# A change to a kernel

A Trainium2 kernel in Tile for eight cores. Each change is traced through the code before it is run; then its result is given, and at the end why.

## The inputs

From the reference program:

~~~python
D_MODEL = 1024
BATCH = 1
SEQ = 1024
DEPTH = 1
DN_HEADS = 8
DN_DK = 128
DN_DV = 128
DN_CONV = 4
DN_CHUNK = 64
DIL_GROUPS = ((128, 1), (512, 4), (2048, 16))
DIL_HEADS = 4
DIL_DH = 128
ATT_BLOCK = 128
NORM_EPS = 1e-6
N_DIL = len(DIL_GROUPS)
DN_QK_W = DN_HEADS * DN_DK
DN_V_W = DN_HEADS * DN_DV
DIL_W = DIL_HEADS * DIL_DH
PROJ_SIZES = (DN_QK_W, DN_QK_W, DN_V_W, DN_V_W, DN_HEADS, DN_HEADS,
              N_DIL * DIL_W, N_DIL * DIL_W, N_DIL * DIL_W, DIL_W, D_MODEL, D_MODEL)
PROJ_W = sum(PROJ_SIZES)
kernel_name = "hybrid_deltanet_dilated_alibi_block"
_drawn_inputs = setup_float32
def setup_float32(seed: int = 0) -> dict:
    key = jax.random.key(0)
    ks = jax.random.split(key, 12)
    f32 = jnp.float32
    x = jax.random.normal(ks[0], (BATCH, SEQ, D_MODEL), f32)
    norm_w = 1.0 + 0.01 * jax.random.normal(ks[1], (DEPTH, D_MODEL), f32)
    w_in = jax.random.normal(ks[2], (DEPTH, D_MODEL, PROJ_W), f32) * D_MODEL ** -0.5
    conv_w = jax.random.normal(ks[3], (DEPTH, DN_CONV, 2 * DN_QK_W + DN_V_W), f32) * DN_CONV ** -0.5
    a_log = jnp.log(jax.random.uniform(ks[4], (DEPTH, DN_HEADS), f32, 1.0, 16.0))
    dt = jnp.exp(jax.random.uniform(ks[5], (DEPTH, DN_HEADS), f32, np.log(1e-3), np.log(1e-1)))
    dt_bias = dt + jnp.log(-jnp.expm1(-dt))
    dn_norm_w = 1.0 + 0.01 * jax.random.normal(ks[6], (DEPTH, DN_DV), f32)
    w_o_dn = jax.random.normal(ks[7], (DEPTH, DN_V_W, D_MODEL), f32) * DN_V_W ** -0.5
    w_o_dil = jax.random.normal(ks[8], (DEPTH, DIL_W, D_MODEL), f32) * DIL_W ** -0.5
    w_out = jax.random.normal(ks[9], (DEPTH, D_MODEL, D_MODEL), f32) * D_MODEL ** -0.5
    final_norm_w = 1.0 + 0.01 * jax.random.normal(ks[10], (D_MODEL,), f32)
    return {"x": x, "norm_w": norm_w, "w_in": w_in, "conv_w": conv_w, "a_log": a_log,
            "dt_bias": dt_bias, "dn_norm_w": dn_norm_w, "w_o_dn": w_o_dn, "w_o_dil": w_o_dil,
            "w_out": w_out, "final_norm_w": final_norm_w}
def setup_float32(seed=0):
    import zlib
    import numpy as np
    out = dict(_drawn_inputs(seed))
    spreads = {}
    factors = {'norm_w': 8.0, 'dn_norm_w': 8.0, 'final_norm_w': 5.84}
    for name, (base, spread) in spreads.items():
        noise = np.random.default_rng([zlib.crc32(name.encode()), seed]).standard_normal(out[name].shape)
        drawn = base * np.exp(spread * noise) if base else spread * noise
        out[name] = __import__('jax').numpy.asarray(drawn.astype(out[name].dtype))
    for name, factor in factors.items():
        out[name] = (out[name] * factor).astype(out[name].dtype)
    return out
def setup_inputs():
    return {k: jnp.asarray(v).astype(jnp.bfloat16) for k, v in setup_float32(0).items()}
~~~

## The kernel

This version passes the check below. Parts that the changes do not touch are left out, as marked.

~~~python
import numpy as np
import concourse.bass as bass
from concourse import mybir
BF = mybir.dt.bfloat16
F32 = mybir.dt.float32
F16 = mybir.dt.float16
ACTF = mybir.ActivationFunctionType
ALU = mybir.AluOpType
AX = mybir.AxisListType
EPS = 1e-6
C_QA, C_KA, C_VA, C_ZA, C_BA = 0, 1024, 2048, 3072, 4096
C_QB, C_KB, C_VB, C_ZB, C_GA, C_GB = 4112, 5648, 7184, 8720, 9232, 10256
LEVELS = (2, 4, 8, 16, 32, 64)
def input_shard_spec():
    return {}
def _tables():
    import ml_dtypes
    bf = ml_dtypes.bfloat16
    t = np.arange(128)
    ident = np.eye(128, dtype=np.float32)
    minc = (t[:, None] <= t[None, :]).astype(np.float32)
    msx = (t[:, None] > t[None, :]).astype(np.float32)
# ... lines 23 to 32 left out
    for b, m in zip(LEVELS, lv[1:]):
        odd = np.arange(128).reshape(-1, 2, b)[:, 1].reshape(-1)
        cols.append(np.tile(m.T[:, odd], (1, 4)))
    masks = np.concatenate(cols, axis=1).astype(np.uint16)
    BIG = 1e30
    L = np.arange(128)
    d0 = np.zeros((2, 2, 128, 1152), np.float32)
    keys = (np.arange(8)[:, None] * 128 + tok[None, :]).reshape(-1)
    for par in range(2):
        for a in range(2):
# ... lines 43 to 46 left out
            d0[par, a] = np.where((d >= 0) & (d <= 128), d, BIG)
    def g1(lq, lk):
        d = lq[:, None] - lk[None, :]
        return np.where((d >= 0) & (d <= 128), d, BIG)
    def g2(lq, lk):
        d = lq[:, None] - lk[None, :]
        ok = (d >= 0) & (d % 4 == 0) & (d // 4 <= 128)
        return np.where(ok, d // 4, BIG)
# ... lines 55 to 63 left out
def kernel(tc, ins, outs):
# ... lines 65 to 73 left out
    sl_d = nc.inline_tensor(slopes_np, "c_sl")
    pid = nc.partition_id()
    hd = nc.snap(pid // 2)
    par = nc.snap(pid % 2)
    NL = 1 + len(LEVELS)
    import contextlib
    es = contextlib.ExitStack()
    with es:
        const = es.enter_context(tc.sbuf_pool(name="const", bufs=1))
        big = es.enter_context(tc.sbuf_pool(name="big", bufs=1))
        wk = es.enter_context(tc.sbuf_pool(name="wk", bufs=2))
        sm = es.enter_context(tc.sbuf_pool(name="sm", bufs=3))
        psA = es.enter_context(tc.psum_pool(name="psA", bufs=2))
        psB = es.enter_context(tc.psum_pool(name="psB", bufs=3))
        psC = es.enter_context(tc.psum_pool(name="psC", bufs=3))
        def PA(shape, dt=F32):
            return psA.tile(shape, dt, name="pa", tag="pa")
        def PB(shape, dt=F32):
            return psB.tile(shape, dt, name="pb", tag="pb")
        def PC(shape, dt=F32):
            return psC.tile(shape, dt, name="pc", tag="pc")
        xs = big.tile([128, 8, 1024], BF, name="xs", tag="xs")
        sq = const.tile([128, 640], BF, name="sq")
        sqf = const.tile([128, 256], F32, name="sqf")
        mk = const.tile([128, 128 + (NL - 1) * 256], mybir.dt.uint16, name="mk")
        nw8 = const.tile([8, 128], BF, name="nw8")
        def load_x(n):
            nc.sync.dma_start(out=xs[:, n, :], in_=x[n * 128:(n + 1) * 128, :])
        def load_cols(t, col):
            nc.sync.dma_start(out=t, in_=w_in.rearrange("(k p) c -> p k c", p=128)[:, :, col])
        dnww = big.tile([128, 4, 8, 128], BF, name="dnww", tag="dnw")
        wk_a, wv_a, wq_a, wz_a = (dnww[:, i] for i in range(4))
        wba = const.tile([128, 8, 16], BF, name="wba")
        cw = const.tile([128, 3, 4], BF, name="cw")
        hp = const.tile([128, 2], BF, name="hp")
        dnw = const.tile([128, 1], BF, name="dnw_")
        warm = const.tile([128, 1], F32, name="warm")
        nc.vector.memset(warm[:], 0.0)
        nc.scalar.activation(warm[:], warm[:], ACTF.Softplus)
        load_x(0)
        load_x(1)
# ... lines 115 to 117 left out
        for n in range(3, 8):
            load_x(n)
        load_cols(wk_a, bass.ds(C_KA + pid * 128, 128))
        load_cols(wba[:], slice(C_BA, C_BA + 16))
        load_cols(wv_a, bass.ds(C_VA + pid * 128, 128))
        for i in (1, 2, 0):
            nc.sync.dma_start(out=cw[:, i, :], in_=ins["conv_w"][0].rearrange("j c -> c j")[bass.ds(pid * 128 + i * 1024, 128), :])
        nc.sync.dma_start(out=sq[:, 256:640], in_=sq_d[:, 256:640])
        nc.sync.dma_start(out=hp[:, 0:1], in_=ins["a_log"][0:1, bass.ds(pid, 1)].to_broadcast([128, 1]))
        nc.sync.dma_start(out=hp[:, 1:2], in_=ins["dt_bias"][0:1, bass.ds(pid, 1)].to_broadcast([128, 1]))
        nc.sync.dma_start(out=sqf[:], in_=sqf_d[:, :])
        attw = big.tile([128, 10, 8, 128], BF, name="attw", tag="attw")
        for g in range(3):
            if g == 1:
                nc.sync.dma_start(out=mk[:], in_=mk_d[:, :])
            load_cols(attw[:, 3 + g], bass.ds(C_KB + g * 512 + hd * 128, 128))
            load_cols(attw[:, g], bass.ds(C_QB + g * 512 + hd * 128, 128))
        load_cols(wq_a, bass.ds(C_QA + pid * 128, 128))
        for g in range(3):
            load_cols(attw[:, 6 + g], bass.ds(C_VB + g * 512 + hd * 128, 128))
        load_cols(attw[:, 9], bass.ds(C_ZB + hd * 128, 128))
        load_cols(wz_a, bass.ds(C_ZA + pid * 128, 128))
        nc.sync.dma_start(out=dnw[:], in_=ins["dn_norm_w"].rearrange("o c -> c o"))
        wqb, wkb, wvb, wzb = [attw[:, i] for i in range(3)], [attw[:, 3 + i] for i in range(3)], [attw[:, 6 + i] for i in range(3)], attw[:, 9]
        d0 = const.tile([128, 2, 1152], BF, name="d0")
        for a in range(2):
            nc.sync.dma_start(out=d0[:, a, :], in_=d0_d[bass.ds(par, 1), a].rearrange("o p f -> (o p) f"))
        d12 = const.tile([128, 768], BF, name="d12")
        nc.sync.dma_start(out=d12[:], in_=d12_d[:, :])
        slope = const.tile([128, 3], F32, name="slope")
        nc.sync.dma_start(out=slope[:], in_=sl_d[bass.ds(pid, 1)].rearrange("o p f -> (o p) f"))
        wg = [big.tile([128, 8, 1024], BF, name="wga", tag="xs"), big.tile([128, 8, 1024], BF, name="wgb", tag="wgb")]
        for i in range(2):
            for k in range(0, 8, 4):
                nc.sync.dma_start(out=wg[i][:, k:k + 4, :], in_=w_in[k * 128:(k + 4) * 128, C_GA + i * 1024:C_GA + i * 1024 + 1024].rearrange("(k p) c -> p k c", p=128))
        xo = big.tile([128, 1024], BF, name="xo")
        nc.sync.dma_start(out=xo[:], in_=x[bass.ds(pid * 128, 128), :])
        fnw = const.tile([128, 1024], BF, name="fnw")
        nc.sync.dma_start(out=fnw[:], in_=ins["final_norm_w"][:].unsqueeze(0).to_broadcast([128, 1024]))
        perm, ident, minc, msx, negm = (sq[:, i * 128:(i + 1) * 128] for i in range(5))
        negm = negm.unsqueeze(1).to_broadcast([128, 4, 128])
        mincf, permTf = sqf[:, 0:128], sqf[:, 128:256]
        lvm = [mk[:, 0:128].unsqueeze(1).to_broadcast([128, 4, 128])] + [mk[:, 128 + i * 256:384 + i * 256] for i in range(NL - 1)]
        mh = const.tile([128, 16], F32, name="mh")
        nc.gpsimd.memset(mh[:], -0.5)
        wpow = const.tile([128, 1], F32, name="wpow")
        nc.gpsimd.memset(wpow[:], 1.0)
        nc.gpsimd.tensor_tensor(out=wpow[:], in0=wpow[:], in1=mh[:, 0:1], op=ALU.pow)
        ones = const.tile([128, 128], BF, name="ones")
        nc.gpsimd.memset(ones[:], 1.0)
        onesf = const.tile([128, 128], F32, name="onesf")
        nc.gpsimd.memset(onesf[:], 1.0)
        id16 = const.tile([128, 128], F16, name="id16")
        nc.gpsimd.tensor_copy(out=id16[:], in_=ident)
        identb = ident.unsqueeze(1).to_broadcast([128, 4, 128])
        Tb = [big.tile([128, 4, 128], BF, name=f"Tb{hf}") for hf in range(2)]
        Qb = [[big.tile([128, 4, 128], BF, name=f"Qb{hf}_{i}") for i in range(NL - 1)] for hf in range(2)]
        def after(inst, prev):
            tc.add_manual_dep(inst.ins, prev.ins.name, mybir.DependencyInfo(mybir.DependencyClass.NoSync, mybir.DependencyReason.DATA), reason="order")
            return inst
        def rsqrt(dst, src, n):
            return nc.gpsimd.tensor_tensor(out=dst, in0=src, in1=mh[:, 0:n], op=ALU.pow)
        hT = big.tile([128, 8, 1024], F16, name="hT", tag="hT")
        nwf = const.tile([128, 8], F32, name="nwf")
        wz = const.tile([128, 512], BF, name="wz")
        nc.vector.memset(wz[:], 0.0)
        junkA = wk.tile([128, 1024], BF, name="junkA", tag="t2k")
        junkD = wk.tile([128, 1024], BF, name="junkD", tag="t2k")
        ss = const.tile([128, 8], F32, name="ss")
        rs = const.tile([128, 8], F32, name="rs")
        dgn = [big.tile([128, 128], F16, name=f"dgn{n}", tag=f"dgn{n}") for n in range(8)]
        def square(n):
            if n in (1, 3, 5):
                nc.vector.scalar_tensor_tensor(out=junkD[:], in0=xs[:, n, :], scalar=1.0, in1=xs[:, n, :], op0=ALU.mult, op1=ALU.mult, accum_out=ss[:, n:n + 1])
            else:
                nc.scalar.activation(junkA[:], xs[:, n, :], ACTF.Square, accum_out=ss[:, n:n + 1])
        def rstd(qr):
            sl = slice(2 * qr, 2 * qr + 2)
            nc.gpsimd.tensor_scalar(out=rs[:, sl], in0=ss[:, sl], scalar1=1024 * EPS, scalar2=None, op0=ALU.add)
            rsqrt(rs[:, sl], rs[:, sl], 2)
            n = 2 * qr
            nc.gpsimd.tensor_scalar(out=dgn[n][:], in0=perm, scalar1=rs[:, n:n + 1], scalar2=None, op0=ALU.mult)
        def diag(n):
            nc.vector.tensor_scalar(out=dgn[n][:], in0=perm, scalar1=rs[:, n:n + 1], scalar2=None, op0=ALU.mult)
        def turn(qr, j):
            pt = (PB if j % 2 == 0 else PC)([128, 2, 2, 128])
            for k2 in range(2):
                for n in range(2):
                    nc.tensor.matmul(pt[:, k2, n, :], xs[:, 2 * qr + n, (2 * j + k2) * 128:(2 * j + k2 + 1) * 128], dgn[2 * qr + n][:], start=True, stop=True)
            return qr, j, pt
        def evac(qr, j, pt):
            if j % 2:
                for k2 in range(2):
                    k = 2 * j + k2
                    nc.scalar.activation(hT[:, k, qr * 256:(qr + 1) * 256], pt[:, k2].rearrange("p n c -> p (n c)"), ACTF.Copy, scale=nwf[:, k:k + 1])
            else:
                nc.vector.tensor_tensor(out=hT[:, 2 * j:2 * j + 2, qr * 256:(qr + 1) * 256], in0=pt[:].rearrange("p k n c -> p k (n c)"),
                                        in1=nwf[:, 2 * j:2 * j + 2].unsqueeze(2).to_broadcast([128, 2, 256]), op=ALU.mult)
        def idle(n, cols=512):
            for i in range(n):
                nc.tensor.matmul(pw[:, 0:cols], wz[:, 0:128], wz[:, 0:cols], start=True, stop=True)
        wbas = const.tile([128, 8, 2], BF, name="wbas")
        hpf = const.tile([128, 2], F32, name="hpf")
        ea = const.tile([128, 1], F32, name="ea")
        def proj(w, name):
            u = wk.tile([128, 1032], BF, name="u", tag="u")
            nc.gpsimd.memset(u[:, 0:8], 0.0)
            for hf in range(2):
                p = PA([128, 512])
                for k in range(8):
                    nc.tensor.matmul(p[:], w[:, k, :], hT[:, k, hf * 512:(hf + 1) * 512], start=(k == 0), stop=(k == 7))
                nc.scalar.copy(u[:, 8 + hf * 512:520 + hf * 512].rearrange("p (n l c) -> p n l c", n=4, c=4), p[:].rearrange("p (n c l) -> p n l c", n=4, c=4))
            return u
        def conv(u, idx, name):
            s = big.tile([128, 1024], BF, name=f"s_{name}")
            for hf in range(2):
                p = PA([128, 512])
                for i in range(4):
                    o = 5 + i + hf * 512
                    nc.tensor.matmul(p[:], dg[:, idx * 4 + i, :], u[:, o:o + 512], start=(i == 0), stop=(i == 3))
                th = wk.tile([128, 512], BF, name="th")
                nc.scalar.activation(th[:], p[:], ACTF.Tanh)
                nc.vector.scalar_tensor_tensor(out=s[:, hf * 512:(hf + 1) * 512], in0=th[:], scalar=1.0, in1=p[:], op0=ALU.add, op1=ALU.mult)
            return s
        def sumsq(s):
            s2 = wk.tile([128, 1024], BF, name="s2", tag="hx")
            p = PB([128, 8])
            for n in range(8):
                if n % 4 == 0:
                    nc.scalar.activation(s2[:, n * 128:n * 128 + 512], s[:, n * 128:n * 128 + 512], ACTF.Square)
                nc.tensor.matmul(p[:, n:n + 1], s2[:, n * 128:(n + 1) * 128], ones[:, 0:1], start=True, stop=True)
            return p
        def uview(u, hf):
            return u[:, 8 + hf * 512:520 + hf * 512].rearrange("p (n l c) -> p n l c", n=4, c=4)
        def cview(p):
            return p[:].rearrange("p (n c l) -> p n l c", n=4, c=4)
        uk = wk.tile([128, 1032], BF, name="u", tag="u")
        uv = wk.tile([128, 1032], BF, name="u", tag="u")
        kT = big.tile([128, 1024], BF, name="s_k")
        def kconv(hf):
            p = PA([128, 512])
            for i in range(4):
                o = 5 + i + hf * 512
                nc.tensor.matmul(p[:], dg[:, 4 + i, :], uk[:, o:o + 512], start=(i == 0), stop=(i == 3))
            return p, wk.tile([128, 512], BF, name="th")
        def ktanh(c):
            nc.scalar.activation(c[1][:], c[0][:], ACTF.Tanh)
        def ksilu(hf, p, th):
            nc.vector.scalar_tensor_tensor(out=kT[:, hf * 512:(hf + 1) * 512], in0=th[:], scalar=1.0, in1=p[:], op0=ALU.add, op1=ALU.mult)
        bap = const.tile([128, 8], F32, name="bap")
        beta = const.tile([128, 8], F32, name="beta")
        sp = const.tile([128, 8], F32, name="sp")
        nea = const.tile([128, 1], F32, name="nea")
        spb = sp[:].unsqueeze(2).to_broadcast([128, 8, 128])
        msg = big.tile([128, 8, 128], BF, name="msg")
        gam = big.tile([128, 8, 128], BF, name="gam")
        s2 = wk.tile([128, 1024], BF, name="s2", tag="hx")
        ssk = const.tile([128, 8], F32, name="ssk")
        cc_ = const.tile([128, 8], F32, name="cc_")
        NN = big.tile([128, 8, 128], BF, name="NN")
        cwf = const.tile([128, 3, 4], F32, name="cwf")
        dg = const.tile([128, 12, 128], BF, name="dg")
        U = [None, None]
        fills = Tb + Qb[0] + Qb[1]
        def fill(n):
            for t_ in fills[:n]:
                nc.vector.tensor_copy(out=t_[:], in_=identb)
            del fills[:n]
        def gamma_mm(hf):
            sl = slice(hf * 4, hf * 4 + 4)
            p = PB([128, 4, 128])
            nc.tensor.matmul(p[:], minc, msg[:, sl, :], start=True, stop=True)
            return p
        def kscale(hf):
            sl = slice(hf * 4, hf * 4 + 4)
            p = PC([128, 4])
            for n in range(4):
                nc.tensor.matmul(p[:, n:n + 1], s2[:, hf * 512 + n * 128:hf * 512 + (n + 1) * 128], ones[:, 0:1], start=True, stop=True)
            nc.vector.tensor_scalar(out=ssk[:, sl], in0=p[:], scalar1=EPS, scalar2=None, op0=ALU.add)
            rk2 = sm.tile([128, 4], F32, name="rk2")
            nc.vector.reciprocal(rk2[:], ssk[:, sl])
            nc.vector.scalar_tensor_tensor(out=cc_[:, sl], in0=rk2[:], scalar=-1.0, in1=beta[:, sl], op0=ALU.mult, op1=ALU.mult)
        def kk(hf):
            p = PC([128, 4, 128])
            for c in range(4):
                ts = slice((hf * 4 + c) * 128, (hf * 4 + c + 1) * 128)
                nc.tensor.matmul(p[:, c, :], kT[:, ts], kT[:, ts], start=True, stop=True)
            return p
        def tbase(hf, p):
            for c in range(4):
                n = hf * 4 + c
                nc.vector.scalar_tensor_tensor(out=NN[:, n, :], in0=p[:, c, :], scalar=cc_[:, n:n + 1], in1=gam[:, n, :], op0=ALU.mult, op1=ALU.mult)
            nc.vector.copy_predicated(out=Tb[hf][:], mask=lvm[0], data=NN[:, hf * 4:hf * 4 + 4, :])
        def ubase(hf):
            p = PB([128, 4, 128], BF)
            for c in range(4):
                nc.tensor.transpose(p[:, c, :], Tb[hf][:, c, :], ident)
            u = big.tile([128, 4, 128], BF, name=f"U{hf}")
            nc.scalar.copy(u[:], p[:])
            U[hf] = u
        def half(ap, b, par_):
            return ap.rearrange("p c (k e b) -> p (c k) e b", e=2, b=b)[:, :, par_, :]
        def halfc(ap, c, b, par_):
            return ap[:, c, :].rearrange("p (k e b) -> p k e b", e=2, b=b)[:, :, par_, :]
        def level(i, hf, part):
            b = LEVELS[i - 1]
            t, u, q_ = Tb[hf], U[hf], Qb[hf][i - 1]
            sh = dict(k=64 // b, b=b)
            if part == 0:
                p = PB([128, 256])
                for c in range(4):
                    nc.tensor.matmul(p[:, c * 64:(c + 1) * 64].rearrange("p (k b) -> p k b", **sh), NN[:, hf * 4 + c, :], halfc(u, c, b, 1), start=True, stop=True)
                r_ = nc.vector.copy_predicated(out=half(q_[:], b, 1), mask=lvm[i].rearrange("p (k b) -> p k b", b=b), data=p[:].rearrange("p (k b) -> p k b", b=b))
                return r_
            p = PB([128, 256])
            for c in range(4):
                nc.tensor.matmul(p[:, c * 64:(c + 1) * 64].rearrange("p (k b) -> p k b", **sh), t[:, c, :], halfc(q_, c, b, 1), start=True, stop=True)
            nc.scalar.copy(half(u[:], b, 1), p[:].rearrange("p (k b) -> p k b", b=b))
            if i < NL - 1:
                p = PB([128, 256])
                for c in range(4):
                    nc.tensor.matmul(p[:, c * 64:(c + 1) * 64].rearrange("p (k b) -> p k b", **sh), q_[:, c, :], halfc(t, c, b, 0), start=True, stop=True)
                if hf:
                    nc.vector.tensor_copy(out=half(t[:], b, 0), in_=p[:].rearrange("p (k b) -> p k b", b=b))
                else:
                    nc.scalar.copy(half(t[:], b, 0), p[:].rearrange("p (k b) -> p k b", b=b))
        kb0 = big.tile([128, 1024], F16, name="kb0")
        def kbproj(p, hf, ks):
            for k in ks:
                nc.tensor.matmul(p[:], wkb[0][:, k, :], hT[:, k, hf * 512:(hf + 1) * 512], start=(k == 0), stop=(k == 7))
        def vproj(p, hf, ks):
            for k in ks:
                nc.tensor.matmul(p[:], wv_a[:, k, :], hT[:, k, hf * 512:(hf + 1) * 512], start=(k == 0), stop=(k == 7))
        ET = mybir.EngineType
        with tc.manual_schedule(engines={ET.PE, ET.Activation, ET.DVE, ET.Pool}):
            pw = psA.tile([128, 512], F32, name="pw", tag="pa")
# ... lines 354 to 356 left out
            rstd(0)
            square(2)
            idle(2)
            pn = PB([128, 8])
            nc.tensor.matmul(pn[:], nw8[:], ident[0:8, 0:8], start=True, stop=True)
            nc.vector.tensor_scalar(out=nwf[:], in0=pn[:], scalar1=32.0, scalar2=None, op0=ALU.mult)
            diag(1)
            square(3)
            rstd(1)
            square(4)
            pt = []
            for j in range(4):
                pt.append(turn(0, j))
# ... lines 370 to 372 left out
            evac(*pt[0])
            diag(3)
            square(6)
            square(5)
            rstd(2)
            square(7)
            rstd(3)
            nc.gpsimd.memset(uk[:, 0:8], 0.0)
            nc.gpsimd.memset(uv[:, 0:8], 0.0)
            nc.gpsimd.tensor_scalar(out=cwf[:], in0=cw[:], scalar1=0.5, scalar2=None, op0=ALU.mult)
            for i in (4, 5, 6, 7):
                nc.gpsimd.tensor_scalar(out=dg[:, i, :], in0=ident, scalar1=cwf[:, i // 4, i % 4:i % 4 + 1], scalar2=None, op0=ALU.mult)
            evac(*pt[2])
            pt = []
            for j in range(4):
                pt.append(turn(1, j))
                idle(1, 512)
            evac(*pt[0])
            diag(5)
            evac(*pt[2])
            evac(*pt[1])
            evac(*pt[3])
            diag(7)
            nc.vector.tensor_copy(out=wbas[:], in_=wba[:].rearrange("p k (s h) -> p k s h", s=2)[:, :, :, bass.ds(pid, 1)].rearrange("p k s o -> p k (s o)"))
            nc.vector.tensor_copy(out=hpf[:], in_=hp[:])
            pk0 = PA([128, 512])
            for j in range(4):
                evac(*turn(2, j))
                for k in (2 * j, 2 * j + 1):
                    nc.tensor.matmul(pk0[:], wk_a[:, k, :], hT[:, k, 0:512], start=(k == 0), stop=(k == 7))
            nc.scalar.copy(uview(uk, 0), cview(pk0))
            pv0 = PA([128, 512])
            for j in range(4):
                evac(*turn(3, j))
                vproj(pv0, 0, (2 * j, 2 * j + 1))
            pba = PC([128, 8, 2])
            for n in range(8):
                for k in range(8):
                    nc.tensor.matmul(pba[:, n, :], hT[:, k, n * 128:(n + 1) * 128], wbas[:, k, :], start=(k == 0), stop=(k == 7))
            c0 = kconv(0)
            nc.scalar.copy(uview(uv, 0), cview(pv0))
            nc.scalar.activation(sp[:], pba[:, :, 1], ACTF.Softplus, bias=hpf[:, 1:2])
            nc.vector.tensor_copy(out=bap[:], in_=pba[:, :, 0])
            nc.scalar.activation(ea[:], hpf[:, 0:1], ACTF.Exp)
            nc.vector.tensor_scalar(out=nea[:], in0=ea[:], scalar1=-1.0, scalar2=None, op0=ALU.mult)
            pk1 = PA([128, 512])
            for k in range(8):
                nc.tensor.matmul(pk1[:], wk_a[:, k, :], hT[:, k, 512:1024], start=(k == 0), stop=(k == 7))
                if k == 3:
                    pbe = PB([128, 8])
                    nc.tensor.matmul(pbe[:], permTf, bap[:], start=True, stop=True)
            for hf in range(2):
                nc.vector.tensor_tensor(out=msg[:, hf * 4:hf * 4 + 4, :], in0=msx.unsqueeze(1).to_broadcast([128, 4, 128]), in1=spb[:, hf * 4:hf * 4 + 4, :], op=ALU.mult)
            g0 = gamma_mm(0)
            ktanh(c0)
            ksilu(0, *c0)
            fill(2)
            nc.scalar.activation(beta[:], pbe[:], ACTF.Tanh, scale=0.5)
            nc.vector.tensor_scalar(out=beta[:], in0=beta[:], scalar1=0.5, scalar2=0.5, op0=ALU.mult, op1=ALU.add)
            nc.scalar.activation(gam[:, 0:4, :], g0[:], ACTF.Exp, scale=nea[:])
            nc.scalar.activation(s2[:, 0:512], kT[:, 0:512], ACTF.Square)
            nc.scalar.copy(uview(uk, 1), cview(pk1))
            g1 = gamma_mm(1)
            kk0 = kk(0)
            kscale(0)
            c1 = kconv(1)
            ktanh(c1)
            tbase(0, kk0)
            nc.scalar.activation(gam[:, 4:8, :], g1[:], ACTF.Exp, scale=nea[:])
            pv1 = PA([128, 512])
            vproj(pv1, 1, range(0, 4))
            ubase(0)
            ksilu(1, *c1)
            for i in (8, 9, 10, 11):
                nc.vector.tensor_scalar(out=dg[:, i, :], in0=ident, scalar1=cwf[:, i // 4, i % 4:i % 4 + 1], scalar2=None, op0=ALU.mult)
            fill(2)
            nc.scalar.activation(s2[:, 512:1024], kT[:, 512:1024], ACTF.Square)
            vproj(pv1, 1, range(4, 8))
            kk1 = kk(1)
            kscale(1)
            level(1, 0, 0)
            fill(10)
            tbase(1, kk1)
            nc.scalar.copy(uview(uv, 1), cview(pv1))
            pkb = PA([128, 512])
            kbproj(pkb, 0, range(0, 4))
            level(1, 0, 1)
            ubase(1)
            kbproj(pkb, 0, range(4, 8))
            nc.scalar.copy(kb0[:, 0:512], pkb[:])
            level(1, 1, 0)
            last = level(2, 0, 0)
        for i in range(1, NL):
            for hf in range(2):
                if i + hf > 2:
                    level(i, hf, 0)
                if i + hf > 1:
                    level(i, hf, 1)
        rk = const.tile([128, 8], F32, name="rk")
        rsqrt(rk[:], ssk[:], 8)
        br = const.tile([128, 8], F32, name="br")
        after(nc.vector.tensor_tensor(out=br[:], in0=beta[:], in1=rk[:], op=ALU.mult), last)
        vT = conv(uv, 2, "v")
        vb = big.tile([128, 8, 128], BF, name="vb", tag="msg")
        pv = PB([128, 8, 128], BF)
        for n in range(8):
            nc.tensor.transpose(pv[:, n, :], vT[:, n * 128:(n + 1) * 128], ident)
        nc.vector.tensor_tensor(out=vb[:], in0=pv[:], in1=br[:].unsqueeze(2).to_broadcast([128, 8, 128]), op=ALU.mult)
        hTp = big.tile([128, 8, 2, 256], F16, name="hTp")
        for k in range(8):
            nc.gpsimd.tensor_copy(out=hTp[:, k].rearrange("p a (n l) -> p n a l", n=8), in_=hT[:, k].rearrange("p (n a q l) -> p q n a l", n=8, a=2, q=2)[:, bass.ds(par, 1)].rearrange("p q n a l -> p (q n) a l"))
        for i in (0, 1, 2, 3):
            nc.gpsimd.tensor_scalar(out=dg[:, i, :], in0=ident, scalar1=cwf[:, i // 4, i % 4:i % 4 + 1], scalar2=None, op0=ALU.mult)
        qb, kb, vv = [], [], []
        for g_ in range(3):
            p = PA([128, 512])
            for k in range(8):
                nc.tensor.matmul(p[:], wqb[g_][:, k, :], hTp[:, k].rearrange("p a l -> p (a l)"), start=(k == 0), stop=(k == 7))
            t = big.tile([128, 2, 256], F16, name=f"qb{g_}")
            nc.scalar.activation(t[:].rearrange("p a l -> p (a l)"), p[:], ACTF.Copy, scale=128 ** -0.5)
            qb.append(t)
            if g_ == 0:
                t = kb0
                p = PA([128, 512])
                kbproj(p, 1, range(8))
                nc.scalar.copy(t[:, 512:1024], p[:])
            else:
                p = PA([128, 512])
                for k in range(8):
                    nc.tensor.matmul(p[:], wkb[g_][:, k, :], hTp[:, k].rearrange("p a l -> p (a l)"), start=(k == 0), stop=(k == 7))
                t = big.tile([128, 2, 256], F16, name=f"kb{g_}")
                nc.scalar.copy(t[:].rearrange("p a l -> p (a l)"), p[:])
            kb.append(t)
        def scores(a, B):
            q0, q1, q2 = (qb[i][:, a, B * 128:(B + 1) * 128] for i in range(3))
            n0, nk = (512, 128) if B == 0 else (640, 256)
            W = n0 + 2 * nk
            ks = 0 if B == 0 else 384
            s = wk.tile([128, 1152], F32, name="s")
            pieces = [(q0, kb[0][:, ks:ks + 512], d0[:, a, B * 512:B * 512 + 512], 0, 512, 0)]
            if B:
                pieces.append((q0, kb[0][:, ks + 512:ks + 640], d0[:, a, 1024:1152], 512, 128, 0))
            o1 = 0 if B == 0 else 128
            pieces.append((q1, kb[1][:, a, 0:nk], d12[:, o1:o1 + nk], n0, nk, 1))
            pieces.append((q2, kb[2][:, a, 0:nk], d12[:, 384 + o1:384 + o1 + nk], n0 + nk, nk, 2))
            for qq, kk, dd, off, wd, g_ in pieces:
                p = PC([128, 512])
                nc.tensor.matmul(p[:, 0:wd], qq, kk, start=True, stop=True)
                nc.vector.scalar_tensor_tensor(out=s[:, off:off + wd], in0=dd, scalar=slope[:, g_:g_ + 1], in1=p[:, 0:wd], op0=ALU.mult, op1=ALU.add)
            nm = sm.tile([128, 1], F32, name="nm")
            nc.vector.tensor_reduce(out=nm[:], in_=s[:, 0:W], axis=AX.X, op=ALU.max, negate=True)
            pr = wk.tile([128, 1152], F16, name="pr", tag="hx")
            den = sm.tile([128, 1], F32, name="den")
            nc.scalar.activation(pr[:, 0:W], s[:, 0:W], ACTF.Exp, bias=nm[:], accum_out=den[:])
            rd = sm.tile([128, 1], F32, name="rd")
            nc.vector.reciprocal(rd[:], den[:])
            return W, ks, n0, nk, pr, rd
        def values():
            t = big.tile([128, 8, 128], BF, name="vb0")
            for hf in range(2):
                p = PA([128, 4, 128])
                for c in range(4):
                    n = hf * 4 + c
                    for k in range(8):
                        nc.tensor.matmul(p[:, c, :], hT[:, k, n * 128:(n + 1) * 128], wvb[0][:, k, :], start=(k == 0), stop=(k == 7))
                nc.vector.tensor_copy(out=t[:, hf * 4:hf * 4 + 4, :], in_=p[:])
            vv.append(t)
            for g_ in (1, 2):
                p = PA([128, 4, 128])
                for c in range(4):
                    for k in range(8):
                        nc.tensor.matmul(p[:, c, :], hTp[:, k, c // 2, (c % 2) * 128:(c % 2 + 1) * 128], wvb[g_][:, k, :], start=(k == 0), stop=(k == 7))
                t = big.tile([128, 4, 128], BF, name=f"vb{g_}")
                nc.vector.tensor_copy(out=t[:], in_=p[:])
                vv.append(t)
            zb = big.tile([128, 4, 128], BF, name="zb")
            p = PA([128, 4, 128])
            for c in range(4):
                for k in range(8):
                    nc.tensor.matmul(p[:, c, :], hTp[:, k, c // 2, (c % 2) * 128:(c % 2 + 1) * 128], wzb[:, k, :], start=(k == 0), stop=(k == 7))
            th = wk.tile([128, 4, 128], BF, name="th")
            nc.scalar.activation(th[:], p[:], ACTF.Tanh, scale=0.5)
            nc.vector.scalar_tensor_tensor(out=zb[:], in0=th[:], scalar=1.0, in1=p[:], op0=ALU.add, op1=ALU.mult)
            return zb
        obS = big.tile([128, 8, 2, 32], BF, name="obS")
        def attend(a, B, st):
            W, ks, n0, nk, pr, rd = st
            nb = W // 128
            pT = wk.tile([128, 9, 128], F16, name="pT", tag="t2k")
            for b0 in range(0, nb, 8):
                b1 = min(nb, b0 + 8)
                p = PC([128, 8, 128], F16)
                for b in range(b0, b1):
                    nc.tensor.transpose(p[:, b - b0, :], pr[:, b * 128:(b + 1) * 128], id16[:])
                nc.scalar.copy(pT[:, b0:b1, :], p[:, 0:b1 - b0, :])
            vl = [vv[0][:, ks // 128 + i, :] for i in range(n0 // 128)]
            for g_ in (1, 2):
# ... lines 570 to 573 left out
            ob = sm.tile([128, 128], BF, name="ob")
# ... lines 575 to 581 left out
        gcl = const.tile([128, 16], F32, name="gcl")
        nc.vector.tensor_copy(out=gcl[:], in_=pg[:])
        ee = const.tile([128, 24], F32, name="ee")
        nc.scalar.activation(ee[:, 0:16], gcl[:], ACTF.Exp, scale=nea[:])
        gd = const.tile([128, 8], F32, name="gd")
        nc.vector.tensor_tensor(out=gd[:], in0=gcl[:, 8:16], in1=gcl[:, 0:8], op=ALU.subtract)
        nc.scalar.activation(ee[:, 16:24], gd[:], ACTF.Exp, scale=nea[:])
        ce = const.tile([128, 8], F32, name="ce")
        nc.vector.tensor_tensor(out=ce[:], in0=cc_[:], in1=ee[:, 0:8], op=ALU.mult)
        kw = big.tile([128, 8, 128], BF, name="kw")
        kd = big.tile([128, 8, 128], BF, name="kd")
# ... lines 593 to 597 left out
        wT = big.tile([128, 8, 128], BF, name="wT", tag="gam")
        uu, mx_ = [], []
        for hf in range(2):
            wn = big.tile([128, 4, 128], BF, name=f"wn{hf}", tag=f"Qb{hf}_0")
# ... lines 602 to 605 left out
            u_ = big.tile([128, 4, 128], BF, name=f"uu{hf}", tag=f"Qb{hf}_2")
# ... lines 607 to 611 left out
            m_ = big.tile([128, 4, 128], BF, name=f"mx{hf}", tag=f"Qb{hf}_1")
# ... lines 613 to 617 left out
        for hf in range(2):
# ... lines 619 to 622 left out
        Sb = [big.tile([128, 4, 128], BF, name=f"Sb{hf}", tag=f"Qb{hf}_3") for hf in range(2)]
        S32 = None
        for n in range(7):
# ... lines 626 to 628 left out
            S32_n = wk.tile([128, 128], F32, name="S32")
# ... lines 630 to 639 left out
        mg = big.tile([128, 8, 128], BF, name="mg")
        nc.gpsimd.tensor_tensor(out=mg[:], in0=minc.unsqueeze(1).to_broadcast([128, 8, 128]), in1=spb, op=ALU.mult)
        gamT = big.tile([128, 8, 128], BF, name="gamT")
        eg = big.tile([128, 8, 128], BF, name="eg")
        for hf in range(2):
# ... lines 645 to 654 left out
        qe = const.tile([128, 8], F32, name="qe")
        nc.vector.tensor_scalar(out=qe[:], in0=pq2[:], scalar1=EPS, scalar2=EPS * 128, op0=ALU.add, op1=ALU.mult)
        qdT = big.tile([128, 1024], BF, name="qdT")
        nc.vector.tensor_tensor(out=qdT[:], in0=qT[:], in1=eg[:].rearrange("p n t -> p (n t)"), op=ALU.mult)
        aq = big.tile([128, 8, 128], BF, name="aq")
        for hf in range(2):
# ... lines 661 to 670 left out
        zT = big.tile([128, 1024], BF, name="zT")
        for hf in range(2):
# ... lines 673 to 675 left out
            th = wk.tile([128, 512], BF, name="th")
# ... lines 677 to 681 left out
        dnwf = const.tile([128, 1], F32, name="dnwf")
        nc.vector.tensor_scalar(out=dnwf[:], in0=dnw[:], scalar1=0.5, scalar2=None, op0=ALU.mult)
        oaT = big.tile([128, 8, 128], BF, name="oaT", tag="eg")
        for hf in range(2):
# ... lines 686 to 690 left out
            vn = big.tile([128, 4, 128], BF, name=f"vn{hf}", tag=f"Qb{hf}_4")
# ... lines 692 to 698 left out
            so = sm.tile([128, 4], F32, name="so")
            for c in range(4):
                junk2 = sm.tile([128, 128], BF, name="junk2")
                nc.scalar.activation(junk2[:], po[:, c, :], ACTF.Square, accum_out=so[:, c:c + 1])
            mo = sm.tile([128, 4], F32, name="mo")
            nc.vector.scalar_tensor_tensor(out=mo[:], in0=so[:], scalar=1.0 / 128, in1=qe[:, sl], op0=ALU.mult, op1=ALU.add)
            ro = sm.tile([128, 4], F32, name="ro")
            rsqrt(ro[:], mo[:], 4)
            og = wk.tile([128, 4, 128], BF, name="og", tag="th")
# ... lines 708 to 714 left out
        RG = [list(range(8))]
# ... lines 716 to 718 left out
        oaG = big.tile([128, 8, 128], BF, name="oaG", tag="s_k")
        tile_mesh_alltoall_device(tc, oaG[:], oaT[:], replica_groups=RG)
        attend(1, 1, st3)
        obG = big.tile([128, 8, 64], BF, name="obG")
        tile_mesh_alltoall_device(tc, obG[:], obS[:].rearrange("p s a l -> p s (a l)"), replica_groups=RG)
        wod = big.tile([128, 8, 1024], BF, name="wod", tag="attw")
        nc.sync.dma_start(out=wod[:], in_=ins["w_o_dn"][0].rearrange("(k p) c -> p k c", p=128))
        wol = big.tile([128, 4, 1024], BF, name="wol", tag="dnw")
        nc.sync.dma_start(out=wol[:], in_=ins["w_o_dil"][0].rearrange("(k p) c -> p k c", p=128))
        wou = big.tile([128, 8, 1024], BF, name="wou", tag="hT")
        nc.sync.dma_start(out=wou[:], in_=ins["w_out"][0].rearrange("(k p) c -> p k c", p=128))
        hTo = big.tile([128, 8, 128], F16, name="hTo")
        for k in range(8):
            nc.gpsimd.tensor_copy(out=hTo[:, k, :].rearrange("p (l c) -> p c l", c=4), in_=hT[:, k, bass.ds(pid * 128, 128)].rearrange("p (c l) -> p c l", c=4))
        tg = big.tile([128, 16, 128], BF, name="tg", tag="tg")
# ... lines 734 to 740 left out
        ev = big.tile([128, 8, 1024], BF, name="ev", tag="wgb")
        for r in range(1, 8):
            nc.vector.memset(ev[:, r, :], 0.0)
        mT = big.tile([128, 8, 128], BF, name="mT", tag="s_q")
        for q2_ in range(2):
# ... lines 746 to 757 left out
            m1 = wk.tile([128, 4, 128], F32, name="m1", tag="s")
            nc.vector.scalar_tensor_tensor(out=m1[:], in0=tg[:, 8 + q2_ * 4:12 + q2_ * 4, :], scalar=1.0, in1=pb_[:], op0=ALU.add, op1=ALU.mult)
            m2 = wk.tile([128, 4, 128], F32, name="m2", tag="s")
            nc.vector.scalar_tensor_tensor(out=m2[:], in0=tg[:, sl, :], scalar=1.0, in1=pa_[:], op0=ALU.add, op1=ALU.mult)
            nc.vector.tensor_tensor(out=mT[:, sl, :], in0=m1[:], in1=m2[:], op=ALU.add)
        xr = wk.tile([128, 1024], F32, name="xr", tag="s")
        ssx = const.tile([128, 2], F32, name="ssx")
        for hf in range(2):
# ... lines 766 to 769 left out
            junk = wk.tile([128, 1024], BF, name="junk", tag="t2k")
            nc.scalar.activation(junk[:, 0:512], xr[:, hf * 512:(hf + 1) * 512], ACTF.Square, accum_out=ssx[:, hf:hf + 1])
        mx = sm.tile([128, 1], F32, name="mx")
        nc.vector.tensor_tensor(out=mx[:], in0=ssx[:, 0:1], in1=ssx[:, 1:2], op=ALU.add)
        nc.vector.tensor_scalar(out=mx[:], in0=mx[:], scalar1=1.0 / 1024, scalar2=EPS, op0=ALU.mult, op1=ALU.add)
        rx = sm.tile([128, 1], F32, name="rx")
        rsqrt(rx[:], mx[:], 1)
        y = big.tile([128, 1024], BF, name="y", tag="hTo")
# ... lines 778 to 796 left out
~~~

## The check

Each version is built for the chip and then run in the instruction-level simulator with its race detector on. The run must end, and the outputs must be finite and agree with the reference within bounds. A version can fail by a data race, a semaphore race, a deadlock, NaN or inf, wrong values, a read of memory that it has not written, or a refusal by the build. The simulator fills memory that was never written with NaN and refuses most reads of bytes that still belong to an earlier tile. Tile gives a tile its slot at its first write; tiles of one tag take their slots in the order in which the code first writes them, while other ready work may be reordered; a deadlock over slots is found when the kernel is built.

## Change 1, to the kernel above

~~~diff
--- before.py
+++ after.py
@@ -158,6 +158,10 @@
         negm = negm.unsqueeze(1).to_broadcast([128, 4, 128])
         mincf, permTf = sqf[:, 0:128], sqf[:, 128:256]
         lvm = [mk[:, 0:128].unsqueeze(1).to_broadcast([128, 4, 128])] + [mk[:, 128 + i * 256:384 + i * 256] for i in range(NL - 1)]
+        uk = wk.tile([128, 1032], BF, name="u", tag="u")
+        uv = wk.tile([128, 1032], BF, name="u", tag="u")
+        nc.gpsimd.memset(uk[:, 0:8], 0.0)
+        nc.gpsimd.memset(uv[:, 0:8], 0.0)
         mh = const.tile([128, 16], F32, name="mh")
         nc.gpsimd.memset(mh[:], -0.5)
         wpow = const.tile([128, 1], F32, name="wpow")
@@ -196,6 +200,8 @@
             nc.gpsimd.tensor_scalar(out=rs[:, sl], in0=ss[:, sl], scalar1=1024 * EPS, scalar2=None, op0=ALU.add)
             rsqrt(rs[:, sl], rs[:, sl], 2)
             n = 2 * qr
+            if qr == 0:
+                return
             nc.gpsimd.tensor_scalar(out=dgn[n][:], in0=perm, scalar1=rs[:, n:n + 1], scalar2=None, op0=ALU.mult)
         def diag(n):
             nc.vector.tensor_scalar(out=dgn[n][:], in0=perm, scalar1=rs[:, n:n + 1], scalar2=None, op0=ALU.mult)
@@ -251,8 +257,6 @@
             return u[:, 8 + hf * 512:520 + hf * 512].rearrange("p (n l c) -> p n l c", n=4, c=4)
         def cview(p):
             return p[:].rearrange("p (n c l) -> p n l c", n=4, c=4)
-        uk = wk.tile([128, 1032], BF, name="u", tag="u")
-        uv = wk.tile([128, 1032], BF, name="u", tag="u")
         kT = big.tile([128, 1024], BF, name="s_k")
         def kconv(hf):
             p = PA([128, 512])
@@ -360,6 +364,7 @@
             pn = PB([128, 8])
             nc.tensor.matmul(pn[:], nw8[:], ident[0:8, 0:8], start=True, stop=True)
             nc.vector.tensor_scalar(out=nwf[:], in0=pn[:], scalar1=32.0, scalar2=None, op0=ALU.mult)
+            diag(0)
             diag(1)
             square(3)
             rstd(1)
@@ -377,8 +382,7 @@
             rstd(2)
             square(7)
             rstd(3)
-            nc.gpsimd.memset(uk[:, 0:8], 0.0)
-            nc.gpsimd.memset(uv[:, 0:8], 0.0)
+            nc.gpsimd.tensor_copy(out=wbas[:], in_=wba[:].rearrange("p k (s h) -> p k s h", s=2)[:, :, :, bass.ds(pid, 1)].rearrange("p k s o -> p k (s o)"))
             nc.gpsimd.tensor_scalar(out=cwf[:], in0=cw[:], scalar1=0.5, scalar2=None, op0=ALU.mult)
             for i in (4, 5, 6, 7):
                 nc.gpsimd.tensor_scalar(out=dg[:, i, :], in0=ident, scalar1=cwf[:, i // 4, i % 4:i % 4 + 1], scalar2=None, op0=ALU.mult)
@@ -393,81 +397,97 @@
             evac(*pt[1])
             evac(*pt[3])
             diag(7)
-            nc.vector.tensor_copy(out=wbas[:], in_=wba[:].rearrange("p k (s h) -> p k s h", s=2)[:, :, :, bass.ds(pid, 1)].rearrange("p k s o -> p k (s o)"))
             nc.vector.tensor_copy(out=hpf[:], in_=hp[:])
+            def dgv(n):
+                for i in n:
+                    nc.vector.tensor_scalar(out=dg[:, i, :], in0=ident, scalar1=cwf[:, i // 4, i % 4:i % 4 + 1], scalar2=None, op0=ALU.mult)
             pk0 = PA([128, 512])
             for j in range(4):
                 evac(*turn(2, j))
                 for k in (2 * j, 2 * j + 1):
                     nc.tensor.matmul(pk0[:], wk_a[:, k, :], hT[:, k, 0:512], start=(k == 0), stop=(k == 7))
+                if j % 2 == 0:
+                    fill(2)
             nc.scalar.copy(uview(uk, 0), cview(pk0))
-            pv0 = PA([128, 512])
+            pba = PC([128, 8, 2])
+            def ba(n):
+                for k in range(8):
+                    nc.tensor.matmul(pba[:, n, :], hT[:, k, n * 128:(n + 1) * 128], wbas[:, k, :], start=(k == 0), stop=(k == 7))
             for j in range(4):
                 evac(*turn(3, j))
-                vproj(pv0, 0, (2 * j, 2 * j + 1))
-            pba = PC([128, 8, 2])
-            for n in range(8):
-                for k in range(8):
-                    nc.tensor.matmul(pba[:, n, :], hT[:, k, n * 128:(n + 1) * 128], wbas[:, k, :], start=(k == 0), stop=(k == 7))
+                ba(j)
+                if j % 2 == 0:
+                    fill(2)
+            for n in range(4, 8):
+                ba(n)
             c0 = kconv(0)
-            nc.scalar.copy(uview(uv, 0), cview(pv0))
+            fill(2)
             nc.scalar.activation(sp[:], pba[:, :, 1], ACTF.Softplus, bias=hpf[:, 1:2])
             nc.vector.tensor_copy(out=bap[:], in_=pba[:, :, 0])
             nc.scalar.activation(ea[:], hpf[:, 0:1], ACTF.Exp)
-            nc.vector.tensor_scalar(out=nea[:], in0=ea[:], scalar1=-1.0, scalar2=None, op0=ALU.mult)
             pk1 = PA([128, 512])
-            for k in range(8):
-                nc.tensor.matmul(pk1[:], wk_a[:, k, :], hT[:, k, 512:1024], start=(k == 0), stop=(k == 7))
-                if k == 3:
-                    pbe = PB([128, 8])
-                    nc.tensor.matmul(pbe[:], permTf, bap[:], start=True, stop=True)
+            def k1(ks):
+                for k in ks:
+                    nc.tensor.matmul(pk1[:], wk_a[:, k, :], hT[:, k, 512:1024], start=(k == 0), stop=(k == 7))
+            k1(range(0, 2))
+            pbe = PB([128, 8])
+            nc.tensor.matmul(pbe[:], permTf, bap[:], start=True, stop=True)
             for hf in range(2):
                 nc.vector.tensor_tensor(out=msg[:, hf * 4:hf * 4 + 4, :], in0=msx.unsqueeze(1).to_broadcast([128, 4, 128]), in1=spb[:, hf * 4:hf * 4 + 4, :], op=ALU.mult)
+            nc.vector.tensor_scalar(out=nea[:], in0=ea[:], scalar1=-1.0, scalar2=None, op0=ALU.mult)
             g0 = gamma_mm(0)
+            k1(range(2, 8))
             ktanh(c0)
+            nc.scalar.activation(beta[:], pbe[:], ACTF.Tanh, scale=0.5)
             ksilu(0, *c0)
-            fill(2)
-            nc.scalar.activation(beta[:], pbe[:], ACTF.Tanh, scale=0.5)
             nc.vector.tensor_scalar(out=beta[:], in0=beta[:], scalar1=0.5, scalar2=0.5, op0=ALU.mult, op1=ALU.add)
             nc.scalar.activation(gam[:, 0:4, :], g0[:], ACTF.Exp, scale=nea[:])
             nc.scalar.activation(s2[:, 0:512], kT[:, 0:512], ACTF.Square)
             nc.scalar.copy(uview(uk, 1), cview(pk1))
+            kk0 = kk(0)
+            pv0 = PA([128, 512])
+            kscale(0)
             g1 = gamma_mm(1)
-            kk0 = kk(0)
-            kscale(0)
+            vproj(pv0, 0, range(0, 1))
             c1 = kconv(1)
+            nc.scalar.activation(gam[:, 4:8, :], g1[:], ACTF.Exp, scale=nea[:])
             ktanh(c1)
+            dgv((8, 9, 10, 11))
             tbase(0, kk0)
-            nc.scalar.activation(gam[:, 4:8, :], g1[:], ACTF.Exp, scale=nea[:])
-            pv1 = PA([128, 512])
-            vproj(pv1, 1, range(0, 4))
+            vproj(pv0, 0, range(1, 5))
             ubase(0)
             ksilu(1, *c1)
-            for i in (8, 9, 10, 11):
-                nc.vector.tensor_scalar(out=dg[:, i, :], in0=ident, scalar1=cwf[:, i // 4, i % 4:i % 4 + 1], scalar2=None, op0=ALU.mult)
-            fill(2)
             nc.scalar.activation(s2[:, 512:1024], kT[:, 512:1024], ACTF.Square)
-            vproj(pv1, 1, range(4, 8))
+            vproj(pv0, 0, range(5, 8))
+            nc.scalar.copy(uview(uv, 0), cview(pv0))
             kk1 = kk(1)
             kscale(1)
             level(1, 0, 0)
-            fill(10)
+            pv1 = PA([128, 512])
+            vproj(pv1, 1, range(0, 2))
             tbase(1, kk1)
+            level(1, 0, 1)
+            vproj(pv1, 1, range(2, 6))
+            ubase(1)
+            level(2, 0, 0)
+            vproj(pv1, 1, range(6, 8))
             nc.scalar.copy(uview(uv, 1), cview(pv1))
+            level(1, 1, 0)
             pkb = PA([128, 512])
-            kbproj(pkb, 0, range(0, 4))
-            level(1, 0, 1)
-            ubase(1)
+            kbproj(pkb, 0, range(0, 2))
+            level(2, 0, 1)
+            level(1, 1, 1)
+            kbproj(pkb, 0, range(2, 4))
+            level(3, 0, 0)
+            last = level(2, 1, 0)
             kbproj(pkb, 0, range(4, 8))
             nc.scalar.copy(kb0[:, 0:512], pkb[:])
-            level(1, 1, 0)
-            last = level(2, 0, 0)
+        done = {(1, 0, 0), (1, 0, 1), (2, 0, 0), (2, 0, 1), (1, 1, 0), (1, 1, 1), (3, 0, 0), (2, 1, 0)}
         for i in range(1, NL):
             for hf in range(2):
-                if i + hf > 2:
-                    level(i, hf, 0)
-                if i + hf > 1:
-                    level(i, hf, 1)
+                for part in range(2):
+                    if (i, hf, part) not in done:
+                        level(i, hf, part)
         rk = const.tile([128, 8], F32, name="rk")
         rsqrt(rk[:], ssk[:], 8)
         br = const.tile([128, 8], F32, name="br")
~~~

### Trace

1. The diff, hunk by hunk.
 - a) `uk`, `uv` (pool wk, tag "u", 2 slots) and their `[:, 0:8]` memsets move ahead of `mh`.
 - b) `rstd` returns early for `qr == 0`, so Pool no longer writes `dgn[0]`.
 - c) The old `uk`/`uv` definitions go.
 - d) `diag(0)` on DVE is added before `diag(1)`.
 - e) The Pool memsets inside the schedule go. The `wbas` copy moves from DVE to Pool.
 - f) `dgv` is defined. `fill(2)` appears in both turn loops at even j, and once after `c0`. `pba` is interleaved as `ba(j)`, and `pv0` is delayed.
 - g) `pk1` is split around `pbe`, and `nea` moves down.
 - h) The old `fill(2)`, `fill(2)`, `fill(10)` go. `vproj`, `kbproj` and the level calls are reordered, and `level(2,0,1)`, `level(1,1,1)`, `level(3,0,0)` and `level(2,1,0)` enter the block. `done` drives the remaining levels.

2. Are `uk` and `uv` still defined before use? Their memsets are the first writes of tag "u", which has `bufs=2`, so both slots are taken early. The printed `proj` asks for the same tag later. `kconv(1)` reads up to column 5+3+512+511 = 1031. Columns 0..7 come from the memset, 8..519 from the `uview(uk, 0)` copy and 520..1031 from the `uview(uk, 1)` copy, which precedes `c1 = kconv(1)`. `kconv(0)` reads 5..519. Complete.

3. Who writes `dgn[0]` before `turn(0, j)`? `rstd(0)` produces `rs[:, 0:2]` and then returns. `diag(0)` computes `perm` times `rs[:, 0:1]` on DVE, and the turns come after it. The operands are in SBUF and of the same form as in `diag(1)`. The writer exists.

4. Is the Pool copy into `wbas` legal? Both sides are SBUF tiles, and Pool reads `wba` with a `bass.ds(pid, 1)` slice. Only PSUM is closed to Pool. The first `ba(0)` comes later in the code, and Tile draws the edge from the write to that read.

5. PA slots (2), by first write: `pw`, `pk0`, `c0`, `pk1`, `pv0`, `c1`, `pv1`, `pkb`. Could one wait on a reader queued behind it?
 - `c0` needs `pw`, whose last `idle` is in the turn(1) loop.
 - `pk1` needs `pk0`, read by the `uview(uk, 0)` copy ahead of it.
 - `pv0` needs `c0`, last read by `ksilu(0, *c0)` above.
 - `c1` needs `pk1`, whose copy to `uview(uk, 1)` is above.
 - `pv1` can take `pv0`'s slot after its copy.
 - `pkb` can take `c1`'s after `ksilu(1, *c1)`.
 Each release precedes its waiter on every queue, so no cycle over PA.

6. PC and PB slots (3 each). `pba` stays live through turn(3), whose j = 1 and j = 3 tiles are evacuated at once, so at most two PC slots are live. Later `kk0` and `kscale(0)` follow the reads of `pba`; `kk1` comes after `tbase(0, kk0)`. In PB, `pbe`, `g0` and `g1` fill three slots. The next request, in `ubase(0)`, comes after `beta` read `pbe` and `gam` read both g tiles. Levels evacuate each tile at once. No cycle.

7. Does `ba` read finished `hT`? `ba(0)`..`ba(3)` use tokens 0..511, from quarters 0 and 1, evacuated before either loop. `ba(4)`..`ba(7)` use 512..1023, after all four `evac(*turn(3, j))`. In the bank, each n group runs k = 0..7 without another `pba` group between. A start clears bits and not data, as the Trainium skill's PSUM page says, so finished groups keep their sums. Turn matmuls between groups go to other banks. The value is sound.

8. `nea`: `ea` is written by the Exp earlier, `nea` is computed before `g0`, and its first reader is the `gam[:, 0:4, :]` Exp. `pbe` reads `bap`, copied above. `dg` 8..11 are written by `dgv` before `conv(uv, 2, "v")`. All have writers.

9. Level order. For hf 0: `ubase(0)`, (1,0,0), (1,0,1), (2,0,0), (2,0,1), (3,0,0). For hf 1: `tbase(1)`, `ubase(1)`, (1,1,0), (1,1,1), (2,1,0). `done` holds exactly those eight. The loop then gives (2,1,1), (3,0,1), (3,1,0), (3,1,1), and so on to i = 6. No level is skipped or repeated, and `last` receives the DVE instruction that part 0 returns.

10. Do the fills still cover their list? `fills = Tb + Qb[0] + Qb[1]`. `LEVELS` has 6 entries, so NL - 1 = 6 and the list holds 2 + 6 + 6 = 14 tiles. The old calls are 2 + 2 + 10 = 14, exactly all of them. The new calls:
 - turn(2), j = 0: Tb0, Tb1; j = 2: Qb0_0, Qb0_1.
 - turn(3), j = 0: Qb0_2, Qb0_3; j = 2: Qb0_4, Qb0_5.
 - after `c0`: Qb1_0, Qb1_1.
 The sum is 10. Qb1_2, Qb1_3, Qb1_4 and Qb1_5 remain in the list. The diff adds no other `fill`. Lines 354 to 356 and 370 to 372 are left out; the old count already reaches 14 without them.

11. Does anything else write the four tiles before they are read? Take level(3, 1, ·): b = LEVELS[2] = 8 and q_ = Qb[1][2]. Part 0 does `copy_predicated(out=half(q_[:], b, 1), mask=lvm[i]...)`. It touches only the odd 8-column blocks, columns 8..15, 24..31 and on to 120..127 of each chunk, and there only where the mask is set. Columns 0..7, 16..23 and the other even blocks get no write from any printed line. `u_`, with tag Qb1_2, belongs to later code.

12. Are those columns read? Part 1 first uses `halfc(q_, c, b, 1)`, the odd blocks, as the moving operand. Then 3 < NL - 1 = 6 holds, so `nc.tensor.matmul(..., q_[:, c, :], halfc(t, c, b, 0), ...)` takes all 128 columns of Qb1_2 as stationary operand, even blocks included. Their diagonal of ones and zeros elsewhere was supplied by `identb` in `fill`. Without it these bytes were never written, and the memory holds NaN fill. The mask construction is partly left out, but the even-block read does not depend on mask values.

13. Is the other half covered, and the middle and last levels of hf 1? Qb0_0..Qb0_5 were all filled. Level (2,1) uses Qb1_1, filled. Levels (4,1) and (5,1) repeat the whole-tile read on Qb1_3 and Qb1_4. Level (6,1) reads only odd blocks of Qb1_5, whose unmasked elements have no writer either. The first exposed tile is Qb1_2.

14. Weighing: the slot orders, moved reads and bank uses close. The missing four fills are met on every schedule, since no instruction writes the even blocks of Qb1_2. The forecast is a read of memory never written, at level 3 of the second half. NaN would be the nearest alternative label.

Verdict before the run: it reads memory that it has not written, or goes out of bounds (chance of passing: 3 in 100).

### Result

The version read memory that it had not written, or went out of bounds.

~~~text
concourse.bass_interp.WorkerFailure: Worker process crashed during simulation: 1 (exit code 1), 2 (exit code 1), 3 (exit code 1), 4 (exit code 1), 5 (exit code 1), 6 (exit code 1), 7 (exit code 1), 8 (exit code 1)
Worker 1 raised RuntimeError: Attempt to read data for sbuf tensor Qb1_2_244 (id: 42) accessed memory that's partially uninitialized
(The other workers' errors are in this exception's `raised`, and on stderr.)
~~~

## Trying a fix

Steps 10 to 12 found this fault: `Qb1_2_244` (id 42) in worker 1's message is Qb1_2, first of the four tiles that ten fills leave unwritten. The repair can supply `fill(4)` before level 3 of hf 1; the old `fill(10)` spot, after `level(1, 0, 0)`, suffices.

~~~diff
--- before.py
+++ after.py
@@ -464,4 +464,5 @@
             kscale(1)
             level(1, 0, 0)
+            fill(4)
             pv1 = PA([128, 512])
             vproj(pv1, 1, range(0, 2))
~~~

The fills now sum to 2 + 2 + 2 + 2 + 2 + 4 = 14, the length of the list, so Qb1_2 to Qb1_5 hold `identb` before any level of the second half writes their odd blocks. The copies run on DVE, need only `ident`, and take no new space or slot. What remains is the risk that the first fault hid a second one in the reordered levels or in the moved `wbas` copy and slots; no such fault shows in the printed lines. Chance of passing: 90 in 100.

The patched version passed the check.

The run confirms that filling the last four tiles removes the uninitialised read and that no second fault shows; the patched version was not run on a chip. The patch cures the fault. It keeps the change's ten early fills; the four added copies stand on DVE between `level(1, 0, 0)` and `tbase(1, kk1)`. The turn loops, which already hold `fill(2)` calls, would be another place.

## Why change 1 failed

The deciding rule, that memory must be written before it is read, comes from the check and the message; the need for all 14 tiles comes from the code. Before the change, `fill(10)` emptied the list before any later level ran. A chip would be harmed: the matmul would use leftover bytes in place of the identity's ones and zeros, so the levels would compute wrong numbers (not run).

The trace in hindsight. The forecast was right. Step 10 decided it, by counting 10 filled tiles against 14 and naming the four left out; steps 11 and 12 followed the partial write to the full read. Step 7 rested on left-out lines for the evacuation of `pt[1]` and `pt[3]` of the first quarter, and step 13 on partly left-out masks for Qb1_5. The pass of the patched version supports, in the simulator only, the closings on slots, on the moved Pool copy and on the level order. The trace named no independent second fault; its four exposed tiles have one cause, and the patched version has none of them.

To carry over. When calls that drain a shared initialisation list are moved or resized, add up their counts against the list's length, and check whether a tile left out is later read wider than its masked or half-block write.
